# A change to a kernel

A Trainium2 kernel in Tile for eight cores. Each change is traced through the code before it is run; then its result is given, and at the end why.

## The inputs

From the reference program:

~~~python
D_MODEL = 1024
BATCH = 1
SEQ = 512
DEPTH = 2
HEAD_DIM = 64
N_EVEN = (DEPTH + 1) // 2
N_ODD = DEPTH // 2
NORM_EPS = 1e-6
D_FF = ((8 * D_MODEL // 3 + 255) // 256) * 256
POOL_WINDOWS = (2, 4, 8, 16)
POOL_GROUPS = len(POOL_WINDOWS)
POOL_WIDTH = D_MODEL // 4
POOL_GC = POOL_WIDTH // POOL_GROUPS
ATTN_Q_HEADS = (3 * D_MODEL // 4) // HEAD_DIM
ATTN_KV_HEADS = ATTN_Q_HEADS // 3
GQA_GROUP = ATTN_Q_HEADS // ATTN_KV_HEADS
WINDOW = 128
ATTN_BLOCK = 128
ROPE_THETA = 10000.0
EVEN_IN = POOL_WIDTH + (ATTN_Q_HEADS + 2 * ATTN_KV_HEADS) * HEAD_DIM
EVEN_MIX = POOL_WIDTH + ATTN_Q_HEADS * HEAD_DIM
CONV_CH = D_MODEL // 2
CONV_K = 31
SSM_INNER = D_MODEL
SSM_HEAD_DIM = 64
SSM_HEADS = SSM_INNER // SSM_HEAD_DIM
SSM_GROUPS = 4
SSM_STATE = 128
SSM_CONV = 4
SSM_CHUNK = 128
SSM_XBC = SSM_INNER + 2 * SSM_GROUPS * SSM_STATE
ODD_IN = 2 * CONV_CH + SSM_INNER + SSM_XBC + 2 * SSM_HEADS
ODD_MIX = CONV_CH + SSM_INNER
~~~

## The kernel

This version passes the check below. Parts that the changes do not touch are left out, as marked.

~~~python
import numpy as np
import concourse.bass as bass
from concourse import mybir
BF = mybir.dt.bfloat16
F32 = mybir.dt.float32
I32 = mybir.dt.int32
AF = mybir.ActivationFunctionType
OP = mybir.AluOpType
AX = mybir.AxisListType
GROUPS = [list(range(8))]
P = 128
D = 1024
EPS = 1e-6
# ... lines 14 to 35 left out
def _tables():
# ... lines 37 to 39 left out
    cos = np.tile(np.cos(ang).T, (4, 1)).astype(np.float32)
    sin = np.tile(np.sin(ang).T, (4, 1)).astype(np.float32)
    t["kcs"] = np.stack([cos, sin], 1)
    q = np.zeros((2, P, 2, 2, P), np.float32)
    mask = np.zeros((2, P, 2, 384), np.float32)
    for par in range(2):
        for b in range(2):
            tok = _own_tokens(b, par)
            q[par, :, b, 0] = cos[:, tok] * 0.125
            q[par, :, b, 1] = sin[:, tok] * 0.125
            keys = 128 * b + np.arange(384)
            mask[par, :, b] = np.where(np.abs(tok[:, None] - keys[None]) <= 128, 0.0, NEG)
    t["qcs"] = q
    t["mask"] = mask
    rot = np.zeros((P, P), np.float32)
    for base in (0, 64):
        for i in range(32):
            rot[base + 32 + i, base + i] = -1.0
            rot[base + i, base + 32 + i] = 1.0
    t["rot"] = rot
    pm = np.zeros((4, 2, P, 2, 3, P), np.float32)
    for g, w in enumerate((2, 4, 8, 16)):
# ... lines 62 to 66 left out
        for par in range(2):
            for b in range(2):
                cols = full[128 * b:128 * b + 384][:, _own_tokens(b, par)]
                pm[g, par, :, b] = cols.reshape(3, P, P).transpose(1, 0, 2)
    t["pm"] = pm
    k = np.arange(P)
    tri = np.stack([(k[:, None] <= k[None]), (k[:, None] >= k[None])], 1).astype(np.float32)
    t["tri"] = tri
    t["trineg"] = np.where(tri > 0, 0.0, NEG).astype(np.float32)
    t["ident2"] = np.tile(np.eye(64, dtype=np.float32), (2, 1))
    t["ident"] = np.eye(P, dtype=np.float32)
# ... lines 78 to 84 stand in the diff
    nc = tc.nc
    V, A, G, T, SY = nc.vector, nc.scalar, nc.gpsimd, nc.tensor, nc.sync
    out = outs[0]
    import ml_dtypes
    tabs = _tables()
    def inline(name, arr, dt):
        a = arr.astype(ml_dtypes.bfloat16) if dt == BF else arr.astype(np.float32)
        return nc.inline_tensor(np.ascontiguousarray(a), name="tab_" + name)
# ... lines 93 to 96 left out
    W = es.enter_context(tc.sbuf_pool(name="w", bufs=1))
    EV = contextlib.ExitStack()
    X = es.enter_context(tc.sbuf_pool(name="x", bufs=2))
    TMP = es.enter_context(tc.sbuf_pool(name="tmp", bufs=2))
    E_ = EV.enter_context(tc.sbuf_pool(name="even", bufs=1))
    cur = [W]
    PGU = es.enter_context(tc.psum_pool(name="pgu", bufs=3))
    PDN = es.enter_context(tc.psum_pool(name="pdn", bufs=3))
    PSM = es.enter_context(tc.psum_pool(name="psm", bufs=2))
    def wtile(shape, dt, name):
        return cur[0].tile(shape, dt, name=name, tag=name)
    def load(name, shape, dt, src, eng=SY):
# ... lines 109 to 117 stand in the diff
    def release(n, after=None):
# ... lines 119 to 126 stand in the diff
        return t
    xtok = []
    for b in range(2):
        t = wtile([32, D], BF, f"xtok{b}")
        dma(t[:], ins["x"][0, bass.ds(pid * 32 + 256 * b, 32), :])
        xtok.append(t)
    ident = load("ident", [P, P], BF, inline("ident", tabs["ident"], BF)[:])
    nwr = load("nwr", [96, P], BF, ins["norm_w"].rearrange("l n (j p) -> (l n j) p", p=P))
    ffw = {}
    def load_ffn(l, i):
        t = W.tile([P, 8704], BF, name=f"fw{l}{i}", tag=f"fw{i}")
        for k, n in enumerate(("ffn_w_gate", "ffn_w_up")):
            w = ins[n][l, i].rearrange("(j p) f -> p j f", p=P)
            for hh in range(2):
                o = k * 2816 + hh * 1408
                dma(t[:, o:o + 1408].rearrange("p (j f) -> p j f", j=4), w[:, 4 * hh:4 * hh + 4])
        wd = t[:, 5632:8704].rearrange("p (c d) -> p c d", c=3)
        dma(wd[:, 0, :], ins["ffn_w_down"][l, i, 0:128, :])
        dma(wd[:, 1, :], ins["ffn_w_down"][l, i, 128:256, :])
        dma(wd[0:96, 2, :], ins["ffn_w_down"][l, i, 256:352, :])
        ffw[(l, i)] = t
    load_ffn(0, 0)
    release(100)
    ones = wtile([P, P], BF, "ones")
    V.memset(ones[:], 1.0 / 1024.0)
    onesc = wtile([64, 64], BF, "onesc")
# ... lines 153 to 158 stand in the diff
    V.tensor_copy(out=nwh[:].rearrange("p n j -> p (n j)"), in_=pnw[:])
    for n in (1, 5, 7, 11):
        V.tensor_scalar(out=nwh[:, n, :], in0=nwh[:, n, :], scalar1=0.5, scalar2=None, op0=OP.mult)
    ww = wtile([P, 5, 8], F32, "ww")
    nwp = nwh[:].rearrange("p (k two) j -> p k two j", two=2)
    V.tensor_tensor(out=ww[:], in0=nwp[:, 0:5, 1, :], in1=nwp[:, 1:6, 0, :], op=OP.mult)
    cur[0] = E_
    evw = ins["ev_w_in"][0].rearrange("(j p) c -> p j c", p=P)
    wkk = wtile([P, 8, 128], BF, "wkk")
    wvu = wtile([P, 8, 128], BF, "wvu")
    for h in range(2):
        dma(wkk[:, :, h * 64:h * 64 + 64], evw[:, :, bass.ds(grp * 64 + 1024, 64)])
    dma(wvu[:, :, 0:64], evw[:, :, bass.ds(grp * 64 + 1280, 64)])
    dma(wvu[:, :, 64:128], evw[:, :, bass.ds(grp * 64, 64)])
    wq = wtile([P, 8, 192], BF, "wq")
    dma(wq[:, 0:4], evw[:, 0:4, bass.ds(grp * 192 + 256, 192)])
    dma(wq[:, 4:8], evw[:, 4:8, bass.ds(grp * 192 + 256, 192)])
    rot = load("rot", [P, P], BF, inline("rot", tabs["rot"], BF)[:])
    kcs = load("kcs", [P, 2, 512], BF, inline("kcs", tabs["kcs"], BF)[:])
    qcs = wtile([P, 2, 2, P], F32, "qcs")
    dma(qcs[:], inline("qcs", tabs["qcs"].reshape(2, P, -1), F32)[bass.ds(par, 1)].rearrange("o p (b c t) -> (o p) b c t", b=2, c=2))
    pm = wtile([P, 2, 3, P], BF, "pm")
    dma(pm[:], inline("pm", tabs["pm"].reshape(8, P, -1), BF)[bass.ds(pid, 1)].rearrange("o p (b c t) -> (o p) b c t", b=2, c=3))
    mask = wtile([P, 2, 384], BF, "mask")
    dma(mask[:], inline("mask", tabs["mask"].reshape(2, P, -1), BF)[bass.ds(par, 1)].rearrange("o p (b k) -> (o p) b k", b=2))
    sinkb = load("sinkb", [P, 3], BF, ins["ev_sink"][0:1, :].broadcast_to([P, 3]))
    poolw = load("poolw", [64, 64], BF, ins["ev_pool_w"][0, 0])
    pscale = load("pscale", [64, 1], BF, ins["ev_pool_scale"].rearrange("o c -> c o"))
    wo = wtile([P, 2, D], BF, "wo")
    dma(wo[:, 0, :], ins["ev_w_out"][0, bass.ds(grp * 192 + 256, 128), :])
    dma(wo[0:64, 1, :], ins["ev_w_out"][0, bass.ds(grp * 192 + 384, 64), :])
    dma(wo[64:128, 1, :], ins["ev_w_out"][0, bass.ds(grp * 64, 64), :])
    n_even = len(pending)
    load_ffn(0, 1)
    cur[0] = W
    keep, pending[:] = list(pending), []
    odw = ins["od_w_in"][0].rearrange("(j p) c -> p j c", p=P)
    rows = wtile([32, P], BF, "rows")
    V.memset(rows[:], 0.0)
    cw = ins["ssm_conv_w"][0]
    cb = ins["ssm_conv_b"]
    for s, off in enumerate((pid * 128, grp * 128 + 1024, grp * 128 + 1536)):
        dma(rows[4 * s:4 * s + 4, :], cw[:, bass.ds(off, 128)])
        dma(rows[12 + s:13 + s, :], cb[:, bass.ds(off, 128)])
    dwr = wtile([16, P], BF, "dwr")
    V.memset(dwr[:], 0.0)
    dwsrc = ins["cv_dw_w"][0]
    dma(dwr[0:15, :], dwsrc[0:30, :].rearrange("(i t) c -> i (t c)", t=2))
    dma(dwr[15:16, 0:64], dwsrc[30:31, :])
    vrow = wtile([32, P], BF, "vrow")
    V.memset(vrow[:], 0.0)
    dma(vrow[0:8, :], ins["ssm_norm_w"].rearrange("o (r p) -> (o r) p", p=P))
    dma(vrow[8:16, 0:64], ins["cv_ln_g"].rearrange("o (r p) -> (o r) p", p=64))
    dma(vrow[16:24, 0:64], ins["cv_ln_b"].rearrange("o (r p) -> (o r) p", p=64))
    dma(vrow[24:25, 0:64], ins["cv_dw_b"][:, :])
    alog = load("alog", [P, 2, 2], BF, ins["ssm_A_log"][0:1].broadcast_to([P, 2, 2]))
    dtb = load("dtb", [P, 2, 2], BF, ins["ssm_dt_bias"][0:1].broadcast_to([P, 2, 2]))
    dsk = wtile([P, 1], BF, "dsk")
    for h in range(2):
        dma(dsk[64 * h:64 * h + 64, :], ins["ssm_D"][0:1, h:h + 1].broadcast_to([64, 1]))
    tri = load("tri", [P, 2, P], F32, inline("tri", tabs["tri"], F32)[:])
    trib = load("trib", [P, 2, P], BF, inline("trib", tabs["tri"], BF)[:])
    identf = load("identf", [4, 4], F32, inline("identf", tabs["ident"][:4, :4], F32)[:])
    trineg = load("trineg", [P, 2, P], BF, inline("trineg", tabs["trineg"], BF)[:])
    ident2 = load("ident2", [P, 64], BF, inline("ident2", tabs["ident2"], BF)[:])
    n_small = len(pending)
    wab = wtile([P, 8, 128], BF, "wab")
    dma(wab[:, :, 0:64], odw[:, :, bass.ds(pid * 64, 64)])
    dma(wab[:, :, 64:128], odw[:, :, bass.ds(pid * 64 + 512, 64)])
    wz = wtile([P, 8, 128], BF, "wz")
    wxbc = wtile([P, 8, 3, 128], BF, "wxbc")
    for hh in range(2):
        js = slice(4 * hh, 4 * hh + 4)
        dma(wz[:, js], odw[:, js, bass.ds(pid * 128 + 1024, 128)])
        dma(wxbc[:, js, 0, :], odw[:, js, bass.ds(pid * 128 + 2048, 128)])
        dma(wxbc[:, js, 1, :], odw[:, js, bass.ds(grp * 128 + 3072, 128)])
        dma(wxbc[:, js, 2, :], odw[:, js, bass.ds(grp * 128 + 3584, 128)])
    wdt = wtile([P, 8, 4], BF, "wdt")
    dma(wdt[:, :, 0:2], odw[:, :, bass.ds(pid * 2 + 4096, 2)])
    dma(wdt[:, :, 2:4], odw[:, :, bass.ds(pid * 2 + 4112, 2)])
    odd_pending, pending[:] = list(pending), keep
    odo = wtile([P, 12, D], BF, "odo")
    odo_y, odo_g = odo[:, 0:8], odo[:, 8:12]
    def load_odo():
        for r in range(12):
            lo = 512 + r * 128 if r < 8 else (r - 8) * 128
            dma(odo[:, r, :], ins["od_w_out"][0, lo:lo + 128, :])
    def alltoall(dst, src, pattern, stream):
        with tc.collective(replica_groups=GROUPS, shared_outs=[dst], sems=1, stream=stream) as cc:
# ... lines 248 to 433 stand in the diff
            mm(pp[:64, :], VU[:, b + kb, 64:128], pm[:, b, kb, :], kb == 0, kb == 2)
        pl = TMP.tile([64, P], BF, name="pl", tag="pl")
        V.tensor_copy(out=pl[:], in_=pp[:64, :])
# ... lines 437 to 442 stand in the diff
            lo = 64 * (h % 2)
            mm(sc[:], Q[b][h // 2][lo:lo + 64, :], KT[lo:lo + 64, b * 128:b * 128 + 384], True, False)
            mm(sc[:], ident[:], mask[:, b, :], False, True)
            mx = TMP.tile([P, 1], F32, name="mx", tag="mx")
            V.tensor_reduce(out=mx[:], in_=sc[:], axis=AX.X, op=OP.max)
            ng = TMP.tile([P, 1], F32, name="ng", tag="ng")
            V.tensor_scalar(out=ng[:], in0=mx[:], scalar1=sinkf[:, h:h + 1], scalar2=-1.0, op0=OP.max, op1=OP.mult)
            pr = TMP.tile([P, 384], BF, name="pr", tag="prb")
            dn = TMP.tile([P, 1], F32, name="dnm", tag="dnm")
            A.activation(pr[:], sc[:], AF.Exp, bias=ng[:], accum_out=dn[:])
            es_ = TMP.tile([P, 1], F32, name="es", tag="es")
            A.activation(es_[:], sinkf[:, h:h + 1], AF.Exp, bias=ng[:])
# ... lines 455 to 464 stand in the diff
            if kb == 1:
                A.activation(pt[:], pts[kb][:], AF.Copy)
            else:
                V.tensor_copy(out=pt[:], in_=pts[kb][:])
            mm(po[:64], VU[:, b + kb, 0:64], pt[:], kb == 0, kb == 2)
# ... lines 470 to 475 stand in the diff
            ps = PDN.tile([P, 4, P], F32, name="eo", tag="dn")
            for jj in range(4):
                for c in range(2):
                    mm(ps[:, jj, :], wov[:, c, 4 * jq + jj, :], mix[:, c, :], c == 0, c == 1)
            o = snd[:, :, 4 * jq:4 * jq + 4, :].rearrange("p s j t -> p j s t")
            i = ps[:].rearrange("p j (s t) -> p j s t", s=8)
            if jq:
                V.tensor_copy(out=o, in_=i)
            else:
# ... lines 485 to 530 stand in the diff
    GT = wtile([P, 544], BF, "GT")
    V.memset(GT[:], 0.0)
    XP = wtile([P, 3, 516], BF, "XP")
    V.memset(XP[:], 0.0)
    ZS = wtile([P, 512], BF, "ZS")
    dtr = wtile([P, 4, 4], F32, "dtr")
    def odd_in(b):
        xb = xn[b]
        ps = PGU.tile([P, 2, 256], F32, name="oab", tag="gu")
        for i, w in enumerate((wab, wz)):
            for j in range(8):
                mm(ps[:, i, :], w[:, j, :], xb[:, :, j, :], j == 0, j == 7)
        th = TMP.tile([64, 256], BF, name="th", tag="th")
        A.activation(th[:], ps[64:128, 0, :], AF.Tanh, scale=0.5)
        c0 = 15 + 256 * b
        V.scalar_tensor_tensor(out=GT[0:64, c0:c0 + 256], in0=th[:], scalar=1.0, in1=ps[0:64, 0, :], op0=OP.add, op1=OP.mult)
        V.scalar_tensor_tensor(out=GT[64:128, c0 - 1:c0 + 255], in0=th[:], scalar=1.0, in1=ps[0:64, 0, :], op0=OP.add, op1=OP.mult)
        A.activation(ZS[:, b * 256:b * 256 + 256], ps[:, 1, :], AF.Silu)
        for s in range(3):
            p2 = PGU.tile([P, 256], F32, name="oxb", tag="gu")
            for j in range(8):
                mm(p2[:], wxbc[:, j, s, :], xb[:, :, j, :], j == 0, j == 7)
            V.tensor_copy(out=XP[:, s, 2 + b * 256:258 + b * 256], in_=p2[:])
        pd = PSM.tile([P, 2, 4], F32, name="pd", tag="sm")
        pdt = PSM.tile([4, 256], F32, name="pdt", tag="sm")
        for j in range(8):
            mm(pdt[:], wdt[:, j, :], xb[:, :, j, :], j == 0, j == 7)
        dtT = TMP.tile([4, 256], F32, name="dtT", tag="dtT")
        V.tensor_copy(out=dtT[:], in_=pdt[:])
        for i in range(2):
            mm(pd[:, i, :], dtT[:, i * 128:i * 128 + 128], identf[:], True, True)
        V.tensor_tensor(out=dtr[:, 2 * b:2 * b + 2, :], in0=pd[:], in1=dtbf[:].unsqueeze(1).to_broadcast([P, 2, 4]), op=OP.add)
    for b in range(2):
        odd_in(b)
    pc = PDN.tile([P, 512], F32, name="pc", tag="dn")
    for i in range(16):
        mm(pc[:64, :], DW[:, i, :], GT[:, 2 * i:2 * i + 512], i == 0, i == 15)
    cvs = wtile([64, 8, 2, 32], BF, "cvs")
    A.activation(cvs[:].rearrange("p s b t -> p b s t"), pc[:64, :].rearrange("p (b s t) -> p b s t", b=2, s=8), AF.Identity, bias=vec[0:64, 72:73])
    cvr = wtile([64, 8, 64], BF, "cvr")
    alltoall(cvr[:], cvs[:].rearrange("p s b t -> p s (b t)"), "R p S f -> S p R f", "s0")
    XBC = [wtile([P, 512], BF, f"xbc{s}") for s in range(3)]
    for s in range(3):
        ps = PGU.tile([P, 512], F32, name="c4", tag="gu")
        for k in range(4):
            mm(ps[:], CW[:, 4 * s + k, :], XP[:, s, k:k + 512], k == 0, k == 3)
        A.activation(XBC[s][:], ps[:], AF.Silu, bias=vec[:, 12 + s:13 + s])
# ... lines 578 to 580 left out
    A.preload_act_table_set("natural_log_exp_and_others")
    aneg = wtile([P, 2, 2], F32, "aneg")
    A.activation(aneg[:], alog[:], AF.Exp)
    V.tensor_scalar(out=aneg[:], in0=aneg[:], scalar1=-1.0, scalar2=None, op0=OP.mult)
    ab = t16("ab")
    V.scalar_tensor_tensor(out=ab[:], in0=dtr[:], scalar=-1.0, in1=dtr[:], op0=OP.mult, op1=OP.max)
    ex = t16("ex")
    A.activation(ex[:], ab[:], AF.Exp, scale=-1.0)
    ln = t16("ln")
    A.activation(ln[:], ex[:], AF.Ln, bias=1.0)
    dt = t16("dt")
    V.scalar_tensor_tensor(out=dt[:], in0=dtr[:], scalar=0.0, in1=ln[:], op0=OP.max, op1=OP.add)
    av = t16("av")
    V.tensor_tensor(out=av[:], in0=dt[:], in1=aneg[:].rearrange("p d h -> p (d h)").unsqueeze(1).to_broadcast([P, 4, 4]), op=OP.mult)
    ahi = t16("ahi", BF)
    V.tensor_copy(out=ahi[:], in_=av[:])
    alo = t16("alo", BF)
    V.tensor_tensor(out=alo[:], in0=av[:], in1=ahi[:], op=OP.subtract)
    nhi = t16("nhi", BF)
    V.tensor_scalar(out=nhi[:], in0=ahi[:], scalar1=-1.0, scalar2=None, op0=OP.mult)
    nlo = t16("nlo", BF)
    V.tensor_scalar(out=nlo[:], in0=alo[:], scalar1=-1.0, scalar2=None, op0=OP.mult)
# ... lines 603 to 607 left out
    V.tensor_copy(out=tot[:], in_=pa[:, 0])
    dec = t16("dec")
    V.tensor_tensor(out=dec[:], in0=tot[:], in1=pa[:, 1], op=OP.subtract)
    A.activation(dec[:], dec[:], AF.Exp)
    V.tensor_tensor(out=dec[:], in0=dec[:], in1=dt[:], op=OP.mult)
# ... lines 613 to 625 left out
        V.tensor_tensor(out=Xdt[:, d], in0=xv4, in1=dt[:, :, 2 * d:2 * d + 2].unsqueeze(3).to_broadcast([P, 4, 2, 64]), op=OP.mult)
        V.tensor_tensor(out=Xst[:, :, d], in0=xv4, in1=dec[:, :, 2 * d:2 * d + 2].unsqueeze(3).to_broadcast([P, 4, 2, 64]), op=OP.mult)
    pcb = PDN.tile([P, 4, P], F32, name="pcb", tag="dn")
    for c in range(4):
        mm(pcb[:, c, :], BT[:, c * 128:c * 128 + 128], CT[:, c * 128:c * 128 + 128], True, True)
    CBT = wtile([P, 4, P], BF, "CBT")
    A.activation(CBT[:], pcb[:], AF.Copy)
    pst = [PDN.tile([P, 2, 2, P], F32, name="pst", tag="dn") for _ in range(2)]
    for c in range(4):
        mm(pst[c // 2][:, c % 2].rearrange("p d q -> p (d q)"), Btok[:, c, :], Xst[:, c].rearrange("p d h q -> p (d h q)"), True, True)
    prev = wtile([P, 2, 4, P], F32, "prev")
    prevb = wtile([P, 2, 4, P], BF, "prevb")
    for d in range(2):
        order = (0, 1, 2) if d == 0 else (3, 2, 1)
        step = 1 if d == 0 else -1
        for n, c in enumerate(order):
            st = pst[c // 2][:, c % 2, d, :]
            if n == 0:
                V.tensor_copy(out=prev[:, d, c + step, :], in_=st)
            else:
                for h in range(2):
                    V.scalar_tensor_tensor(out=prev[:, d, c + step, 64 * h:64 * h + 64], in0=prev[:, d, c, 64 * h:64 * h + 64], scalar=cdk[:, c, 2 * d + h:2 * d + h + 1], in1=st[:, 64 * h:64 * h + 64], op0=OP.mult, op1=OP.add)
        lo = 1 if d == 0 else 0
        V.tensor_copy(out=prevb[:, d, lo:lo + 3, :], in_=prev[:, d, lo:lo + 3, :])
    ML, CS = {}, {}
    for d in range(2):
        for h in range(2):
            col = 2 * d + h
            pl = PGU.tile([P, 4, P], F32, name="pl", tag="gu")
            for c in range(4):
                mm(pl[:, c, :], ahi[:, c, col:col + 1].to_broadcast([P, P]), trib[:, d, :], True, False)
                mm(pl[:, c, :], alo[:, c, col:col + 1].to_broadcast([P, P]), trib[:, d, :], False, True)
            ee = TMP.tile([P, 512], BF, name="ee", tag="ee")
            A.activation(ee[:], pl[:].rearrange("p c l -> p (c l)"), AF.Exp)
# ... lines 660 to 662 left out
            pl2 = PGU.tile([P, 4, P], F32, name="pl2", tag="gu")
            for c in range(4):
                mm(pl2[:, c, :], ahi[:, c, col:col + 1].to_broadcast([P, P]), trib[:, d, :], True, False)
                mm(pl2[:, c, :], alo[:, c, col:col + 1].to_broadcast([P, P]), trib[:, d, :], False, False)
                mm(pl2[:, c, :], trib[:, d, :], nhi[:, c, col:col + 1].to_broadcast([P, P]), False, False)
                mm(pl2[:, c, :], trib[:, d, :], nlo[:, c, col:col + 1].to_broadcast([P, P]), False, False)
                mm(pl2[:, c, :], ident[:], trineg[:, d, :], False, True)
            le = TMP.tile([P, 512], BF, name="le", tag="le")
            A.activation(le[:], pl2[:].rearrange("p c l -> p (c l)"), AF.Exp)
# ... lines 672 to 674 left out
    py = PSM.tile([P, 512], F32, name="py2", tag="sm")
    for c in range(4):
        cs_ = slice(c * 128, c * 128 + 128)
        mm(py[:, cs_], DS[:], xT[:, cs_], True, False)
        for h in range(2):
            o = py[64 * h:64 * h + 64, cs_]
            for d in range(2):
                if (d == 0 and c > 0) or (d == 1 and c < 3):
                    mm(o, prevb[:, d, c, 64 * h:64 * h + 64], CS[d, h][:, cs_], False, False)
                mm(o, Xdt[:, d, c, h, :], ML[d, h][:, c, :], False, d == 1)
    ysn = wtile([P, 8, 2, 32], BF, "ysn")
    V.tensor_tensor(out=ysn[:].rearrange("p s b t -> p b s t"), in0=py[:].rearrange("p (b s t) -> p b s t", b=2, s=8), in1=ZS[:].rearrange("p (b s t) -> p b s t", b=2, s=8), op=OP.mult)
    yrc = wtile([P, 8, 64], BF, "yrc")
    alltoall(yrc[:], ysn[:].rearrange("p s b t -> p s (b t)"), "R p S f -> S p R f", "s1")
    pmu = PSM.tile([P, 64], F32, name="pmu", tag="sm")
    for r in range(8):
        mm(pmu[:64, :], onesc[:], cvr[:, r, :], r == 0, r == 7)
    xc = wtile([64, 8, 64], F32, "xc")
# ... lines 693 to 700 stand in the diff
    xcv = xc[:].rearrange("p (r two) t -> p two r t", two=2)
    for two in range(2):
        A.activation(GP[64 * two:64 * two + 64], xcv[:, two], AF.Silu)
    sqy = wtile([P, 8, 64], BF, "sqy")
# ... lines 705 to 713 stand in the diff
    for j in range(8):
        for r in range(4):
# ... lines 716 to 731 stand in the diff
            og = W.tile([P, 8704], BF, name="og1", tag="fw0")[0:32, 0:8192].rearrange("p (r d) -> p r d", r=8)
        else:
# ... lines 734 to 736 stand in the diff
~~~

## The check

Each version is built for the chip and then run in the instruction-level simulator with its race detector on. The run must end, and the outputs must be finite and agree with the reference within bounds. A version can fail by a data race, a semaphore race, a deadlock, NaN or inf, wrong values, a read of memory that it has not written, or a refusal by the build. The simulator fills memory that was never written with NaN and refuses most reads of bytes that still belong to an earlier tile. Tile gives a tile its slot at its first write; tiles of one tag take their slots in the order in which the code first writes them, while other ready work may be reordered; a deadlock over slots is found when the kernel is built.

## Change 1, to the kernel above

~~~diff
--- before.py
+++ after.py
@@ -78,7 +78,9 @@
     return t
 def kernel(tc, ins, outs):
     import contextlib
+    E = mybir.EngineType
     with contextlib.ExitStack() as es:
+        es.enter_context(tc.manual_schedule(engines={E.PE, E.DVE, E.Activation}))
         _body(tc, ins, outs, es)
 def _body(tc, ins, outs, es):
     import contextlib
@@ -109,9 +111,15 @@
         t = wtile(shape, dt, name)
         eng.dma_start(out=t[:], in_=src)
         return t
+    last = [None]
     def mm(o, l, r, start, stop, **k):
-        return T.matmul(o, lhsT=l, rhs=r, start=start, stop=stop, **k)
+        last[0] = T.matmul(o, lhsT=l, rhs=r, start=start, stop=stop, **k)
+        return last[0]
+    def tr(o, i, idn):
+        last[0] = T.transpose(o, i, idn)
+        return last[0]
     pending = []
+    clk = {"pe": 0.0, "dma": 0.0}
     def dma(o, i):
         pending.append((o, i))
     SYNC = mybir.DependencyInfo(mybir.DependencyClass.Sync, mybir.DependencyReason.DATA)
@@ -119,8 +127,44 @@
         for _ in range(min(n, len(pending))):
             o, i = pending.pop(0)
             d = SY.dma_start(out=o, in_=i)
+            size = 1
+            for k in o.shape:
+                size *= k
+            clk["dma"] = max(clk["dma"], clk["pe"]) + max(0.1, size * 2 / 330e3)
             if after is not None:
                 tc.add_manual_dep(d.ins, after.ins.name, SYNC, reason="load pacing")
+    def need(tile):
+        while any(o.tensor is tile.tensor for o, _ in pending):
+            release(1, last[0])
+    def pace():
+        while pending and last[0] is not None and clk["dma"] <= clk["pe"] + 0.2:
+            release(1, last[0])
+    def run(threads):
+        state = [[g, clk["pe"], 1, None] for g in threads]
+        recent = None
+        while state:
+            best = None
+            for st in state:
+                if st[3] is not None and not st[3]():
+                    continue
+                start = max(clk["pe"], st[1])
+                key = (round(start, 3), -st[2], st is not recent, st[1])
+                if best is None or key < best[0]:
+                    best = (key, st)
+            assert best is not None
+            st = best[1]
+            clk["pe"] = max(clk["pe"], st[1])
+            try:
+                dur, lat, prio, cond = next(st[0])
+            except StopIteration:
+                state.remove(st)
+                continue
+            clk["pe"] += dur
+            st[1], st[2], st[3] = clk["pe"] + lat, prio, cond
+            recent = st
+            pace()
+    def seg(dur, lat=0.0, prio=0, cond=None):
+        return dur, lat, prio, cond
     def load(name, shape, dt, src):
         t = wtile(shape, dt, name)
         dma(t[:], src)
@@ -153,6 +197,8 @@
     V.memset(onesc[:], 1.0 / 512.0)
     onesf = wtile([P, P], F32, "onesf")
     V.memset(onesf[:], 1.0)
+    epsr = wtile([1, 64], F32, "epsr")
+    V.memset(epsr[:], EPS)
     pnw = PSM.tile([P, 96], BF, name="pnw", tag="sm")
     T.transpose(pnw[:], nwr[:], ident[:96, :96])
     nwh = wtile([P, 12, 8], F32, "nwh")
@@ -248,186 +294,229 @@
             (recv,) = cc.sems
             inc = cc.remote_dma_broadcast_einops(dst, src, remote_sem=recv, rearrange=pattern)
             cc.wait_inc(recv, inc, acquire=[dst])
+        clk["dma"] = max(clk["dma"], clk["pe"]) + 2.0
     def allgather(dst, src, pattern, stream):
         with tc.collective(replica_groups=GROUPS, shared_outs=[dst], sems=1, stream=stream) as cc:
             (recv,) = cc.sems
             inc = cc.remote_dma_broadcast_einops(dst, src, remote_sem=recv, repeat=pattern)
             cc.wait_inc(recv, inc, acquire=[dst])
-    def rstd(sq, n=8, ones_t=None, np_=P, width=32):
+    def sumsq(sq, eps, n=8, ones_t=None, np_=P, width=32):
         ps = PSM.tile([P, 64], F32, name="st", tag="sm")
         o = ones if ones_t is None else ones_t
         w_ = (slice(0, np_), slice(0, width))
+        mm(ps[w_], onesf[0:1, :np_], eps[0:1, 0:width], True, False)
         for j in range(n):
-            mm(ps[w_], o[:np_, :np_], sq[:np_, j, :], j == 0, j == n - 1)
-        r = TMP.tile([P, 64], F32, name="r", tag="r")
-        ms = TMP.tile([P, 64], F32, name="ms", tag="ms")
-        V.tensor_scalar(out=ms[w_], in0=ps[w_], scalar1=EPS, scalar2=None, op0=OP.add)
-        y = TMP.tile([P, 64], F32, name="y", tag="y")
-        V.tensor_scalar(out=y[w_].bitcast(I32), in0=ms[w_].bitcast(I32), scalar1=-0.5, scalar2=float(0x5F3759DF), op0=OP.mult, op1=OP.add)
-        for it in range(2):
-            a = TMP.tile([P, 64], F32, name="na", tag="na")
-            V.scalar_tensor_tensor(out=a[w_], in0=y[w_], scalar=-0.5, in1=y[w_], op0=OP.mult, op1=OP.mult)
-            V.tensor_tensor(out=a[w_], in0=a[w_], in1=ms[w_], op=OP.mult)
-            o_ = r if it else TMP.tile([P, 64], F32, name="y1", tag="y1")
-            V.scalar_tensor_tensor(out=o_[w_], in0=a[w_], scalar=1.5, in1=y[w_], op0=OP.add, op1=OP.mult)
-            y = o_
+            mm(ps[w_], o[:np_, :np_], sq[:np_, j, :], False, j == n - 1)
+        return ps
+    def rsq(ps, np_=P, width=32, r=None):
+        w_ = (slice(0, np_), slice(0, width))
+        def t(name):
+            return TMP.tile([P, 64], F32, name=name, tag=name)[w_]
+        y, yq, b, c, d = t("y"), t("yq"), t("nb"), t("ncc"), t("nd")
+        r = t("r") if r is None else r
+        V.tensor_scalar(out=y.bitcast(I32), in0=ps[w_].bitcast(I32), scalar1=-0.5, scalar2=float(0x5F3759DF), op0=OP.mult, op1=OP.add)
+        V.tensor_tensor(out=b, in0=ps[w_], in1=y, op=OP.mult)
+        V.tensor_scalar(out=yq, in0=y, scalar1=0.375, scalar2=None, op0=OP.mult)
+        V.tensor_tensor(out=c, in0=b, in1=y, op=OP.mult)
+        V.scalar_tensor_tensor(out=d, in0=c, scalar=-10.0 / 3.0, in1=c, op0=OP.add, op1=OP.mult)
+        V.scalar_tensor_tensor(out=r, in0=d, scalar=5.0, in1=yq, op0=OP.add, op1=OP.mult)
         return r
     def bc_t(w, t):
         return w.unsqueeze(2).to_broadcast([P, 8, t])
     def bc_j(r, n=8):
         return r.unsqueeze(1).to_broadcast([r.shape[0], n, r.shape[1]])
     def gather(snd, b):
-        xn = X.tile([P, 8, 8, 32], BF, name="xn", tag=f"xn{b}", bufs=1)
-        allgather(xn[:], snd, "R p j t -> S p R j t", f"s{b}")
-        return xn
-    def prenorm_send(x, nidx, b):
+        xg = X.tile([P, 8, 8, 32], BF, name="xn", tag=f"xn{b}", bufs=1)
+        allgather(xg[:], snd, "R p j t -> S p R j t", f"s{b}")
+        return xg
+    def square(x):
         sq = TMP.tile([P, 8, 32], BF, name="sq", tag="sq")
-        A.activation(sq[:], x[:], AF.Square)
-        xw = TMP.tile([P, 8, 32], F32, name="xw", tag="xw")
-        V.tensor_tensor(out=xw[:], in0=x[:], in1=bc_t(nwh[:, nidx, :], 32), op=OP.mult)
-        r = rstd(sq)
-        snd = TMP.tile([P, 8, 32], BF, name="agsnd", tag=f"agsnd{b}", bufs=2)
-        V.tensor_tensor(out=snd[:], in0=xw[:], in1=bc_j(r[:, 0:32]), op=OP.mult)
-        return gather(snd[:], b)
+        A.activation(sq[:], x, AF.Square)
+        return sq
+    def tile32(name):
+        return TMP.tile([P, 8, 32], F32, name=name, tag=name)
     def send_scale(x, b):
-        sq = TMP.tile([P, 8, 32], BF, name="sq", tag="sq")
-        A.activation(sq[:], x[:], AF.Square)
-        r = rstd(sq)
+        ps = sumsq(square(x), epsr)
         rs = TMP.tile([P, 32], F32, name="rs", tag=f"rs{b}")
-        V.tensor_copy(out=rs[:], in_=r[:, 0:32])
+        rsq(ps, r=rs[:])
         ra = X.tile([P, 8, 32], F32, name="ra", tag=f"ra{b}")
         allgather(ra[:], rs[:], "R p t -> S p R t", f"r{b}")
-        return ra
-    def postnorm(m, x, nidx, b):
-        sq = TMP.tile([P, 8, 32], BF, name="sq", tag="sq")
-        A.activation(sq[:], m, AF.Square)
-        mw = TMP.tile([P, 8, 32], F32, name="mw", tag="mw")
+        ex = X.tile([P, 32], F32, name="epsx", tag=f"epsx{b}")
+        V.tensor_scalar(out=ex[0:1, :], in0=ps[0:1, 0:32], scalar1=EPS, scalar2=None, op0=OP.mult)
+        return ra, ex
+    def postnorm(m, nidx, b, eps):
+        sq = square(m)
+        mw = tile32("mw")
         V.tensor_tensor(out=mw[:], in0=m, in1=bc_t(nwh[:, nidx, :], 32), op=OP.mult)
-        r = rstd(sq)
-        t = TMP.tile([P, 8, 32], F32, name="t", tag="t")
-        V.tensor_tensor(out=t[:], in0=mw[:], in1=bc_j(r[:, 0:32]), op=OP.mult)
+        yield seg(0.86, 0.4, 1)
+        r = rsq(sumsq(sq, eps))
+        t = tile32("t")
+        V.tensor_tensor(out=t[:], in0=mw[:], in1=bc_j(r), op=OP.mult)
         xo = X.tile([P, 8, 32], F32, name="xs", tag=f"xs{b}")
-        V.tensor_tensor(out=xo[:], in0=t[:], in1=x[:], op=OP.add)
-        return xo
-    def into_ffn(m, x, nidx, b):
-        sq = TMP.tile([P, 8, 32], BF, name="sq", tag="sq")
-        A.activation(sq[:], m, AF.Square)
-        mww = TMP.tile([P, 8, 32], F32, name="mww", tag="mww")
+        V.tensor_tensor(out=xo[:], in0=t[:], in1=x[b][:], op=OP.add)
+        x[b] = xo
+    def into_mixer(m, nidx, b, eps):
+        yield from postnorm(m, nidx, b, eps)
+        sq = square(x[b][:])
+        xw = tile32("xw")
+        V.tensor_tensor(out=xw[:], in0=x[b][:], in1=bc_t(nwh[:, nidx + 1, :], 32), op=OP.mult)
+        yield seg(0.3, 2.5, 1)
+        r = rsq(sumsq(sq, epsr))
+        snd = TMP.tile([P, 8, 32], BF, name="agsnd", tag=f"agsnd{b}", bufs=2)
+        V.tensor_tensor(out=snd[:], in0=xw[:], in1=bc_j(r), op=OP.mult)
+        xn[b] = gather(snd[:], b)
+        yield seg(0.3, 4.2, 0)
+    def into_ffn(m, nidx, b, eps, first=0.86):
+        sq = square(m)
+        mww, mw, xw = tile32("mww"), tile32("mw"), tile32("xw")
         V.tensor_tensor(out=mww[:], in0=m, in1=bc_t(ww[:, nidx // 2, :], 32), op=OP.mult)
-        xw = TMP.tile([P, 8, 32], F32, name="xw", tag="xw")
-        V.tensor_tensor(out=xw[:], in0=x[:], in1=bc_t(nwh[:, nidx + 1, :], 32), op=OP.mult)
-        mw = TMP.tile([P, 8, 32], F32, name="mw", tag="mw")
         V.tensor_tensor(out=mw[:], in0=m, in1=bc_t(nwh[:, nidx, :], 32), op=OP.mult)
-        r = rstd(sq)
-        t = TMP.tile([P, 8, 32], F32, name="t", tag="t")
-        V.tensor_tensor(out=t[:], in0=mww[:], in1=bc_j(r[:, 0:32]), op=OP.mult)
+        yield seg(first, 0.4, 1)
+        ps = sumsq(sq, eps)
+        V.tensor_tensor(out=xw[:], in0=x[b][:], in1=bc_t(nwh[:, nidx + 1, :], 32), op=OP.mult)
+        r = rsq(ps)
+        t = tile32("t")
+        V.tensor_tensor(out=t[:], in0=mww[:], in1=bc_j(r), op=OP.mult)
         snd = TMP.tile([P, 8, 32], BF, name="agsnd", tag=f"agsnd{b}", bufs=2)
         V.tensor_tensor(out=snd[:], in0=t[:], in1=xw[:], op=OP.add)
-        xn = gather(snd[:], b)
-        t2 = TMP.tile([P, 8, 32], F32, name="t2", tag="t2x")
-        V.tensor_tensor(out=t2[:], in0=mw[:], in1=bc_j(r[:, 0:32]), op=OP.mult)
+        xg = gather(snd[:], b)
+        t2 = tile32("t2x")
+        V.tensor_tensor(out=t2[:], in0=mw[:], in1=bc_j(r), op=OP.mult)
         xo = X.tile([P, 8, 32], F32, name="xs", tag=f"xs{b}")
-        V.tensor_tensor(out=xo[:], in0=t2[:], in1=x[:], op=OP.add)
-        return xo, (xn, send_scale(xo, b))
-    def ffn(b, key, xr, loads=(0, 0, 0, 0, 0, 0, 0)):
-        xn, ra = xr
+        V.tensor_tensor(out=xo[:], in0=t2[:], in1=x[b][:], op=OP.add)
+        x[b] = xo
+        yield seg(0.3, 2.9, 1)
+        xn[b] = (xg, *send_scale(xo[:], b))
+        yield seg(0.3, 2.5, 0)
+    def ffn(b, key):
+        xg, ra, epsx = xn[b]
         fw = ffw[key]
-        assert not any(o.tensor is fw.tensor for o, _ in pending), key
+        need(fw)
         rb = ra[:].rearrange("p r t -> p (r t)")
         h = X.tile([P, 3, 256], BF, name="h", tag="h")
         for f in range(3):
             M = MS[f]
-            ps = PGU.tile([P, 2, 256], F32, name="gu", tag="gu")
+            pgu = [PGU.tile([P, 256], F32, name="gu", tag="gu") for g in range(2)]
             for g in range(2):
                 for j in range(8):
                     o = g * 2816 + j * 352 + f * 128
-                    k = mm(ps[:, g, :], fw[:, o:o + 128], xn[:, :, j, :], j == 0, j == 7)
-            gr = TMP.tile([P, 256], F32, name="gr", tag="gr")
-            V.tensor_tensor(out=gr[:M], in0=ps[:M, 0, :], in1=rb[:M], op=OP.mult)
-            sg = TMP.tile([P, 256], BF, name="sg", tag="sg")
-            A.activation(sg[:M], gr[:M], AF.Silu)
-            ur = TMP.tile([P, 256], BF, name="ur", tag="ur")
-            V.tensor_tensor(out=ur[:M], in0=ps[:M, 1, :], in1=rb[:M], op=OP.mult)
-            V.tensor_tensor(out=h[:M, f, :], in0=sg[:M], in1=ur[:M], op=OP.mult)
-            release(loads[f], k)
+                    mm(pgu[g][:], fw[:, o:o + 128], xg[:, :, j, :], j == 0, j == 7)
+                if g == 0:
+                    gr = TMP.tile([P, 256], F32, name="gr", tag="gr")
+                    V.tensor_tensor(out=gr[:M], in0=pgu[0][:M], in1=rb[:M], op=OP.mult)
+                    sg = TMP.tile([P, 256], BF, name="sg", tag="sg")
+                    A.activation(sg[:M], gr[:M], AF.Silu)
+                else:
+                    V.tensor_tensor(out=h[:M, f, :], in0=sg[:M], in1=pgu[1][:M], op=OP.mult)
+                yield seg(0.86)
         snd = X.tile([P, 8, 8, 32], BF, name="rssnd", tag=f"rssnd{b}", bufs=1)
         wdv = fw[:, 5632:8704].rearrange("p (c j q) -> p c j q", c=3, j=8)
-        for jp in range(4):
-            ps = PDN.tile([P, 2, 256], F32, name="dn", tag="dn")
+        pd = [None] * 4
+        def down(jp, fs):
             for jj in range(2):
-                for f in range(3):
+                for f in fs:
                     M = MS[f]
-                    k = mm(ps[:, jj, :], wdv[:M, f, 2 * jp + jj, :], h[:M, f, :], f == 0, f == 2)
-            o = snd[:, :, 2 * jp:2 * jp + 2, :].rearrange("p s j t -> p j s t")
-            i = ps[:].rearrange("p j (s t) -> p j s t", s=8)
-            if jp == 3:
+                    mm(pd[jp][:, jj, :], wdv[:M, f, 2 * jp + jj, :], h[:M, f, :], f == 0 and jj == 0, f == 2 and jj == 1)
+        def evict(jp, jj, eng):
+            o = snd[:, :, 2 * jp + jj[0]:2 * jp + jj[-1] + 1, :].rearrange("p s j t -> p j s t")
+            i = pd[jp][:, jj[0]:jj[-1] + 1].rearrange("p j (s t) -> p j s t", s=8)
+            if eng is V:
                 V.tensor_copy(out=o, in_=i)
             else:
                 A.activation(o, i, AF.Copy)
-            release(loads[3 + jp], k)
+        for jp in range(3):
+            pd[jp] = PDN.tile([P, 2, 256], F32, name="dn", tag="dn")
+            down(jp, (0, 1))
+            yield seg(0.43)
+        for jp in range(3):
+            down(jp, (2,))
+            evict(jp, (0, 1), A if jp != 1 else V)
+            yield seg(0.22)
+        pd[3] = PDN.tile([P, 2, 256], F32, name="dn", tag="dn")
+        down(3, (0, 1, 2))
+        evict(3, (0,), A)
+        evict(3, (1,), V)
         rcv = X.tile([P, 8, 256], BF, name="rsrcv", tag=f"rsrcv{b}", bufs=1)
         alltoall(rcv[:], snd[:].rearrange("p s j t -> p s (j t)"), "R p S f -> S p R f", f"s{b}")
+        yield seg(0.65, 2.9, 1)
         pm_ = PSM.tile([P, 8, 32], F32, name="sum", tag="sm")
         for r in range(8):
             mm(pm_[:].rearrange("p j t -> p (j t)"), ident[:], rcv[:, r, :], r == 0, r == 7)
-        return pm_[:]
+        return pm_[:], epsx
     x = []
     for b in range(2):
         pt = PSM.tile([P, 8, 32], BF, name="xt", tag="sm")
         xv = xtok[b][:].rearrange("t (j p) -> t j p", j=8)
         for j in range(8):
-            T.transpose(pt[:, j, :], xv[:, j, :], ident[:32, :32])
+            tr(pt[:, j, :], xv[:, j, :], ident[:32, :32])
         xs = X.tile([P, 8, 32], F32, name="xs", tag=f"xs{b}")
         V.tensor_copy(out=xs[:], in_=pt[:])
         x.append(xs)
     xn = [None, None]
-    for b in range(2):
+    def begin(b):
         snd = TMP.tile([P, 8, 32], BF, name="agsnd", tag=f"agsnd{b}", bufs=2)
         V.tensor_tensor(out=snd[:], in0=x[b][:], in1=bc_t(nwh[:, 0, :], 32), op=OP.mult)
-        xn[b] = (gather(snd[:], b), send_scale(x[b], b))
-    for b in range(2):
-        m = ffn(b, (0, 0), xn[b], (2, 2, 2, 1, 1, 1, 0) if b == 0 else (2, 2, 2, 1, 1, 1, 0))
-        x[b] = postnorm(m, x[b], 1, b)
-        xn[b] = prenorm_send(x[b], 2, b)
+        xg = gather(snd[:], b)
+        yield seg(0.1, 0.4, 1)
+        xn[b] = (xg, *send_scale(x[b][:], b))
+        yield seg(0.3, 3.0, 0)
+        m, eps = yield from ffn(b, (0, 0))
+        yield from into_mixer(m, 1, b, eps)
     cur[0] = E_
     pscf = wtile([64, 1], F32, "pscf")
-    V.tensor_copy(out=pscf[:], in_=pscale[:])
     sinkf = wtile([P, 3], F32, "sinkf")
-    V.tensor_copy(out=sinkf[:], in_=sinkb[:])
     KT = wtile([P, 512], BF, "KT")
     VU = wtile([P, 4, 128], BF, "VU")
     Q = [[wtile([P, P], BF, f"q{b}0"), wtile([64, P], BF, f"q{b}1")] for b in range(2)]
-    def rope(o, ps, n, cos, sin, width):
-        raw = TMP.tile([P, 256], BF, name="raw", tag="raw")
-        A.activation(raw[:n, :width], ps, AF.Copy)
-        pr = PSM.tile([P, 256], F32, name="pr", tag="sm")
-        mm(pr[:n, :width], rot[:n, :n], raw[:n, :width], True, True)
-        t1 = TMP.tile([P, 256], F32, name="t1", tag="t1")
-        V.tensor_tensor(out=t1[:n, :width], in0=ps, in1=cos, op=OP.mult)
-        t2 = TMP.tile([P, 256], F32, name="t2", tag="t2")
-        V.tensor_tensor(out=t2[:n, :width], in0=pr[:n, :width], in1=sin, op=OP.mult)
-        V.tensor_tensor(out=o, in0=t1[:n, :width], in1=t2[:n, :width], op=OP.add)
+    done = set()
     def even_in(b):
         xb = xn[b]
-        ps = PGU.tile([P, 2, 256], F32, name="kv", tag="gu")
-        for i, w in enumerate((wkk, wvu)):
-            for j in range(8):
-                k = mm(ps[:, i, :], w[:, j, :], xb[:, :, j, :], j == 0, j == 7)
-            release(2, k)
-        rope(KT[:, b * 256:b * 256 + 256], ps[:, 0, :], P, kcs[:, 0, b * 256:b * 256 + 256], kcs[:, 1, b * 256:b * 256 + 256], 256)
+        for t in (wkk, wvu, wq, rot, kcs, qcs):
+            need(t)
+        raws = []
+        def raw(ps, n, width):
+            r = TMP.tile([P, 256], BF, name="raw", tag="raw", bufs=3)
+            A.activation(r[:n, :width], ps, AF.Copy)
+            return r
+        def rope(o, ps, r, n, cos, sin, width):
+            pr = PSM.tile([P, 256], F32, name="pr", tag="sm")
+            mm(pr[:n, :width], rot[:n, :n], r[:n, :width], True, True)
+            t1 = TMP.tile([P, 256], F32, name="t1", tag="t1")
+            V.tensor_tensor(out=t1[:n, :width], in0=ps, in1=cos, op=OP.mult)
+            t2 = TMP.tile([P, 256], F32, name="t2", tag="t2")
+            V.tensor_tensor(out=t2[:n, :width], in0=pr[:n, :width], in1=sin, op=OP.mult)
+            V.tensor_tensor(out=o, in0=t1[:n, :width], in1=t2[:n, :width], op=OP.add)
+        pk, pv = [PGU.tile([P, 256], F32, name="kv", tag="gu") for _ in range(2)]
+        for j in range(8):
+            mm(pk[:], wkk[:, j, :], xb[:, :, j, :], j == 0, j == 7)
+        rk = raw(pk[:], P, 256)
+        yield seg(0.86)
+        for j in range(8):
+            mm(pv[:], wvu[:, j, :], xb[:, :, j, :], j == 0, j == 7)
         vu = TMP.tile([P, 256], BF, name="vu", tag="vu")
-        A.activation(vu[:], ps[:, 1, :], AF.Copy)
-        pt = PSM.tile([P, 2, 128], BF, name="vt", tag="sm")
-        for i in range(2):
-            T.transpose(pt[:, i, :], vu[:, i * 128:i * 128 + 128], ident[:])
-        V.tensor_copy(out=VU[:, 2 * b:2 * b + 2, :], in_=pt[:])
+        A.activation(vu[:], pv[:], AF.Copy)
+        yield seg(0.86)
         pq = PGU.tile([P, 2, P], F32, name="pq", tag="gu")
         for i, (lo, n) in enumerate(((0, 128), (128, 64))):
             for j in range(8):
                 mm(pq[:n, i, :], wq[:, j, lo:lo + n], xb[:, :, j, bass.ds(ppar * 16, 16)], j == 0, j == 7)
+        rq = [raw(pq[:n, i, :], n, P) for i, n in enumerate((128, 64))]
+        yield seg(1.0)
+        rope(KT[:, b * 256:b * 256 + 256], pk[:], rk, P, kcs[:, 0, b * 256:b * 256 + 256], kcs[:, 1, b * 256:b * 256 + 256], 256)
+        pt = PSM.tile([P, 2, 128], BF, name="vt", tag="sm")
+        for i in range(2):
+            tr(pt[:, i, :], vu[:, i * 128:i * 128 + 128], ident[:])
+        V.tensor_copy(out=VU[:, 2 * b:2 * b + 2, :], in_=pt[:])
         for i, n in enumerate((128, 64)):
-            rope(Q[b][i][:], pq[:n, i, :], n, qcs[:n, b, 0, :], qcs[:n, b, 1, :], P)
+            rope(Q[b][i][:], pq[:n, i, :], rq[i], n, qcs[:n, b, 0, :], qcs[:n, b, 1, :], P)
+        done.add(f"in{b}")
+        yield seg(0.5, 1.5, 0, lambda: {"in0", "in1"} <= done and (b == 0 or "attn0" in done))
     def even_attn(b):
+        for t in (pm, mask, sinkb, poolw, pscale, wo):
+            need(t)
+        if b == 0:
+            V.tensor_copy(out=pscf[:], in_=pscale[:])
+            V.tensor_copy(out=sinkf[:], in_=sinkb[:])
         mix = X.tile([P, 2, P], BF, name="mix", tag="mix")
         pp = PSM.tile([P, P], F32, name="pp", tag="sm")
         for kb in range(3):
@@ -437,6 +526,7 @@
         py = PSM.tile([P, P], F32, name="py", tag="sm")
         mm(py[:64, :], poolw[:], pl[:], True, True)
         V.tensor_scalar(out=mix[64:128, 1, :], in0=py[:64, :], scalar1=pscf[:], scalar2=None, op0=OP.mult)
+        pns = []
         pts = [PDN.tile([P, 3, P], BF, name="pts", tag="dn") for _ in range(3)]
         for h in range(3):
             sc = PGU.tile([P, 384], F32, name="sc", tag="gu")
@@ -455,10 +545,14 @@
             V.tensor_tensor(out=dn[:], in0=dn[:], in1=es_[:], op=OP.add)
             rd = TMP.tile([P, 1], F32, name="rd", tag="rd")
             V.reciprocal(out=rd[:], in_=dn[:])
-            pn = TMP.tile([P, 384], BF, name="pn", tag="pn")
+            pn = TMP.tile([P, 384], BF, name="pn", tag="pn", bufs=3)
             V.tensor_scalar(out=pn[:], in0=pr[:], scalar1=rd[:], scalar2=None, op0=OP.mult)
+            pns.append(pn)
+            yield seg(0.33, 0.0, 1)
+        for h in range(3):
             for kb in range(3):
-                T.transpose(pts[kb][:, h, :], pn[:, kb * 128:kb * 128 + 128], ident[:])
+                tr(pts[kb][:, h, :], pns[h][:, kb * 128:kb * 128 + 128], ident[:])
+            yield seg(0.2, 0.5, 1)
         po = PSM.tile([P, 3, P], F32, name="po", tag="sm")
         for kb in range(3):
             pt = TMP.tile([P, 3, P], BF, name="pt", tag="pt")
@@ -470,6 +564,7 @@
         V.tensor_copy(out=mix[0:64, 0, :], in_=po[:64, 0, :])
         A.activation(mix[64:128, 0, :], po[:64, 1, :], AF.Copy)
         V.tensor_copy(out=mix[0:64, 1, :], in_=po[:64, 2, :])
+        yield seg(0.6, 0.6, 1)
         snd = X.tile([P, 8, 8, 16], BF, name="essnd", tag=f"essnd{b}", bufs=1)
         wov = wo[:].rearrange("p c (j q) -> p c j q", j=8)
         for jq in range(2):
@@ -485,46 +580,54 @@
                 A.activation(o, i, AF.Copy)
         rcv = X.tile([P, 8, 8, 16], BF, name="esrcv", tag=f"esrcv{b}", bufs=1)
         alltoall(rcv[:].rearrange("p r j t -> p r (j t)"), snd[:].rearrange("p s j t -> p s (j t)"), "R p S f -> S p R f", f"s{b}")
+        done.add(f"attn{b}")
+        yield seg(1.0, 2.6, 1)
         pm_ = PSM.tile([P, 8, 2, 16], F32, name="esum", tag="sm")
         for q in range(2):
             for g in range(4):
                 mm(pm_[:, :, q, :], ident[:], rcv[:, 2 * g + q, :, :], g == 0, g == 3)
         return pm_[:].rearrange("p j q t -> p j (q t)")
-    for b in range(2):
-        even_in(b)
     load_ffn(1, 0)
     pending.extend(odd_pending)
     load_odo()
-    for b in range(2):
-        m = even_attn(b)
-        x[b], xn[b] = into_ffn(m, x[b], 3, b)
-    for b in range(2):
-        m = ffn(b, (0, 1), xn[b], (4, 4, 4, 3, 3, 3, 0))
-        x[b], xn[b] = into_ffn(m, x[b], 5, b)
-    cur[0] = W
-    pt = PSM.tile([P, 128], BF, name="vt1", tag="sm")
-    T.transpose(pt[:, 0:32], rows[:], ident[:32, :32])
-    T.transpose(pt[:, 32:48], dwr[:], ident[:16, :16])
-    T.transpose(pt[:, 48:80], vrow[:], ident[:32, :32])
-    vec = wtile([P, 80], F32, "vec")
-    V.tensor_copy(out=vec[:], in_=pt[:, 0:80])
-    CW = wtile([P, 12, P], BF, "CW")
-    V.tensor_tensor(out=CW[:], in0=ident[:].unsqueeze(1).to_broadcast([P, 12, P]), in1=vec[:, 0:12].unsqueeze(2).to_broadcast([P, 12, P]), op=OP.mult)
-    DW = wtile([P, 16, 64], BF, "DW")
-    dwh = wtile([P, 16], F32, "dwh")
-    V.tensor_scalar(out=dwh[:], in0=vec[:, 32:48], scalar1=0.5, scalar2=None, op0=OP.mult)
-    V.tensor_tensor(out=DW[:], in0=ident2[:].unsqueeze(1).to_broadcast([P, 16, 64]), in1=dwh[:].unsqueeze(2).to_broadcast([P, 16, 64]), op=OP.mult)
-    dskf = wtile([P, 1], F32, "dskf")
-    V.tensor_copy(out=dskf[:], in_=dsk[:])
-    DS = wtile([P, P], BF, "DS")
-    V.tensor_scalar(out=DS[:], in0=ident[:], scalar1=dskf[:], scalar2=None, op0=OP.mult)
-    dtbf = wtile([P, 4], F32, "dtbf")
-    V.tensor_copy(out=dtbf[:], in_=dtb[:].rearrange("p a b -> p (a b)"))
-    load_ffn(1, 1)
-    for b in range(2):
-        m = ffn(b, (1, 0), xn[b], (2, 2, 2, 1, 1, 1, 1))
-        x[b] = postnorm(m, x[b], 7, b)
-        xn[b] = prenorm_send(x[b], 8, b)
+    def first(b):
+        yield from begin(b)
+        yield from even_in(b)
+        m = yield from even_attn(b)
+        yield from into_ffn(m, 3, b, epsr, 0.5)
+        m, eps = yield from ffn(b, (0, 1))
+        yield from into_ffn(m, 5, b, eps)
+        done.add(f"f01{b}")
+        if b:
+            odd_prep()
+            load_ffn(1, 1)
+        m, eps = yield from ffn(b, (1, 0))
+        yield from into_mixer(m, 7, b, eps)
+    def odd_prep():
+        nonlocal vec, CW, DW, DS, dtbf
+        for t in (rows, dwr, vrow, dsk, dtb, ident2):
+            need(t)
+        cur[0] = W
+        pt = PSM.tile([P, 128], BF, name="vt1", tag="sm")
+        T.transpose(pt[:, 0:32], rows[:], ident[:32, :32])
+        T.transpose(pt[:, 32:48], dwr[:], ident[:16, :16])
+        T.transpose(pt[:, 48:80], vrow[:], ident[:32, :32])
+        vec = wtile([P, 80], F32, "vec")
+        V.tensor_copy(out=vec[:], in_=pt[:, 0:80])
+        CW = wtile([P, 12, P], BF, "CW")
+        V.tensor_tensor(out=CW[:], in0=ident[:].unsqueeze(1).to_broadcast([P, 12, P]), in1=vec[:, 0:12].unsqueeze(2).to_broadcast([P, 12, P]), op=OP.mult)
+        DW = wtile([P, 16, 64], BF, "DW")
+        dwh = wtile([P, 16], F32, "dwh")
+        V.tensor_scalar(out=dwh[:], in0=vec[:, 32:48], scalar1=0.5, scalar2=None, op0=OP.mult)
+        V.tensor_tensor(out=DW[:], in0=ident2[:].unsqueeze(1).to_broadcast([P, 16, 64]), in1=dwh[:].unsqueeze(2).to_broadcast([P, 16, 64]), op=OP.mult)
+        dskf = wtile([P, 1], F32, "dskf")
+        V.tensor_copy(out=dskf[:], in_=dsk[:])
+        DS = wtile([P, P], BF, "DS")
+        V.tensor_scalar(out=DS[:], in0=ident[:], scalar1=dskf[:], scalar2=None, op0=OP.mult)
+        dtbf = wtile([P, 4], F32, "dtbf")
+        V.tensor_copy(out=dtbf[:], in_=dtb[:].rearrange("p a b -> p (a b)"))
+    vec = CW = DW = DS = dtbf = None
+    run([first(0), first(1)])
     release(100)
     EV.close()
     cur[0] = es.enter_context(tc.sbuf_pool(name="odd", bufs=1, reuse_waits="tile"))
@@ -693,8 +796,8 @@
     V.tensor_tensor(out=xc[:], in0=cvr[:], in1=bc_j(pmu[:64, :]), op=OP.subtract)
     sqc = wtile([64, 8, 64], BF, "sqc")
     A.activation(sqc[:], xc[:], AF.Square)
-    rc = rstd(sqc, 8, onesc, 64, 64)
-    V.tensor_tensor(out=xc[:], in0=xc[:], in1=bc_j(rc[:64, 0:64]), op=OP.mult)
+    rc = rsq(sumsq(sqc, epsr, 8, onesc, 64, 64), 64, 64)
+    V.tensor_tensor(out=xc[:], in0=xc[:], in1=bc_j(rc), op=OP.mult)
     V.tensor_tensor(out=xc[:], in0=xc[:], in1=vec[0:64, 56:64].unsqueeze(2).to_broadcast([64, 8, 64]), op=OP.mult)
     V.tensor_tensor(out=xc[:], in0=xc[:], in1=vec[0:64, 64:72].unsqueeze(2).to_broadcast([64, 8, 64]), op=OP.add)
     GP = wtile([P, 4, 64], BF, "GP")
@@ -705,9 +808,9 @@
     A.activation(sqy[:], yrc[:], AF.Square)
     yw = wtile([P, 8, 64], F32, "yw")
     V.tensor_tensor(out=yw[:], in0=yrc[:], in1=bc_t(vec[:, 48:56], 64), op=OP.mult)
-    ry = rstd(sqy, 8, None, P, 64)
+    ry = rsq(sumsq(sqy, epsr, 8, None, P, 64), P, 64)
     YN = wtile([P, 8, 64], BF, "YN")
-    V.tensor_tensor(out=YN[:], in0=yw[:], in1=bc_j(ry[:, 0:64]), op=OP.mult)
+    V.tensor_tensor(out=YN[:], in0=yw[:], in1=bc_j(ry), op=OP.mult)
     po = PDN.tile([P, 8, 64], F32, name="po2", tag="dn")
     ogv = odo_g.rearrange("p r (j q) -> p r j q", j=8)
     oyv = odo_y.rearrange("p r (j q) -> p r j q", j=8)
@@ -716,16 +819,16 @@
             mm(po[:, j, :], ogv[:, r, j, :], GP[:, r, :], r == 0, False)
         for r in range(8):
             mm(po[:, j, :], oyv[:, r, j, :], YN[:, r, :], False, r == 7)
-    for b in range(2):
-        x[b], xn[b] = into_ffn(po[:, :, 32 * b:32 * b + 32], x[b], 9, b)
-    for b in range(2):
-        m = ffn(b, (1, 1), xn[b])
-        x[b] = postnorm(m, x[b], 11, b)
+    def final(b):
+        yield from into_ffn(po[:, :, 32 * b:32 * b + 32], 9, b, epsr, 0.1)
+        m, eps = yield from ffn(b, (1, 1))
+        yield from postnorm(m, 11, b, eps)
         xb = TMP.tile([P, 8, 32], BF, name="xb", tag="xb")
         V.tensor_copy(out=xb[:], in_=x[b][:])
+        yield seg(0.3, 2.5, 1)
         pt = PSM.tile([32, 8, P], BF, name="ot", tag="sm")
         for j in range(8):
-            T.transpose(pt[:, j, :], xb[:, j, :], ident[:])
+            tr(pt[:, j, :], xb[:, j, :], ident[:])
         ot = W.tile([32, D], BF, name="ot", tag=f"xtok{b}")
         V.tensor_copy(out=ot[:].rearrange("t (j p) -> t j p", j=8), in_=pt[:])
         if b:
@@ -734,3 +837,5 @@
             og = W.tile([P, 12, D], BF, name="og0", tag="odo")[0:32, 0:8, :]
         allgather(og, ot[:], "R p d -> S p R d", f"s{b}")
         SY.dma_start(out=out[0, b * 256:b * 256 + 256, :].rearrange("(r t) d -> t r d", t=32), in_=og)
+        yield seg(0.5, 0, 1)
+    run([final(0), final(1)])
~~~

### Trace

1. Hunks, in order.
   - `kernel` enters `tc.manual_schedule` for PE, DVE and Activation.
   - `mm` and `tr` record `last[0]`. `release` gains a modelled clock. New are `need`, `pace`, `run` and `seg`.
   - `epsr` [1,64] F32 is added.
   - `rstd` becomes `sumsq` plus `rsq`, with eps entering through a K=1 matmul.
   - `send_scale` also returns `epsx`. Postnorm, mixer, ffn and even blocks become generators.
   - `ffn` uses one `gu` bank per half, drops `ur`, and keeps three `dn` tiles open. `pn` and `raw` get 3 bufs.
   - The odd set-up moves into `odd_prep`. The convolution norm, the SSM norm and the tail use the new helpers.

2. New names. `epsr` is memset beside `onesf`, before any generator runs. `onesf[0:1, :np_]` and `eps[0:1, 0:width]` are [1,128] and [1,32], both F32, at partition 0, giving [128,32]. For the convolution call they are [1,64] and [1,64]. `epsx` has only row 0 written, and only `eps[0:1, ...]` is read, so no unwritten byte is touched. `vec = CW = DW = DS = dtbf = None` precedes `run`, and `odd_prep` declares them `nonlocal`. It is called by thread 1 before `run` returns, so `odd_in` finds real tiles.

3. Values of `rsq`. The seed is y. Then b = ps·y, c = b·y, d = (c − 10/3)c, r = (d + 5)·0.375y = y(15 − 10c + 3c²)/8. That is the third-order step for the inverse square root; a seed error near 3% falls to about 1e-4. Each instruction has at most one PSUM input (`ps` with `y`). With `r=rs[:]` the shape is [128,32], equal to `w_`. The removed `EPS` add is replaced by the first matmul of `sumsq` with `start=True`; all later ones carry False, so they accumulate onto eps.

4. Does dropping `ur` lose a scale? Gate keeps `rb`; up does not, so `h` and the summed `m` are larger by 1/r per token. The following norm would need eps/r². `V.tensor_scalar(... in0=ps[0:1, 0:32], scalar1=EPS ...)` gives EPS·(mean square + EPS), which is EPS/r². The reduce-scatter returns the same 32 own tokens that `ps` described, and down is linear per token. The scale cancels, both in `postnorm` and in `into_ffn` after an ffn. After attention, `epsr` is passed, which is right there.

5. Accumulation in `down`. The tile [P,2,256] F32 is 2048 bytes, one bank. For jp=0: jj=0,f=0 has start; jj=0,f=1 adds; jj=1,f=0 has no start. The Trainium skill's PSUM page says a starting matmul clears the bits of the whole bank in the quadrants written, and a later one overwrites where the bit is clear. Columns 256–511 are still clear, so jj=1,f=0 overwrites and f=1 adds. Later `down(jp,(2,))` adds to both halves with no start, so nothing is wiped. A second start at jj=1 would have wiped jj=0; the condition `f == 0 and jj == 0` removes it. The two readers of `pd[3]`, ACT and DVE, share a bank; Tile serializes same-bank pairs of two engines.

6. Slots under fixed order: can a first write wait on a read that comes later on the same engine? Between the two threads, that requires tiles held over a yield.
   - `sm`: `m` is read by `square(m)` and the products before the first yield; `ps` of `sumsq` is consumed in its own segment. `pr`, `pt`, `po` and `esum` also end in their segment or its successor's opening lines without a yield between. None is held.
   - `gu`: in `ffn`, `pgu[0]` is read before its yield and `pgu[1]` is written only afterwards. In `even_in`, `pk`, `pv` and `pq` fill all three slots across yields.
   - `dn`: `pd[0..2]` fill all three across yields; so do `pts` in attention.
   The hazards are the last two kinds.

7. `run` decides them. The key is (start, −prio, not recent, ready). The segments of `even_in` and `ffn` have priority 0 and latency 0, so the running thread stays recent and wins ties. A priority-1 segment may cut in; once the cutter has a latency or has ended, the first thread goes on. Cutters during `even_in` are `into_mixer` segments, which use `sm` only. Attention is priority 1 and uses `gu` and `dn`, but its condition `{"in0", "in1"} <= done` excludes any open `even_in`.

8. Attention of thread 1 against the down phase of thread 0: does it cut in with `pd` open? Thread 1 becomes eligible when `done.add(f"attn0")` runs. From there thread 0 must pass latencies 2.6, 0.4, 2.9 and 2.5 plus segments, over 9 units, before its ffn, then six gate segments before `down`. Thread 1 needs about 0.99 + 3×0.7 + 1.2 + 1.0, near 5.3. It is over first. Attention of thread 0 runs while thread 1 is held by `"attn0" in done`. The gate and down segments of two ffns do not interleave, since both enter with priority 0 and the recent thread wins ties.

9. SBUF tags over yields. `sq`, `mw` and `mww` have two slots, and each thread holds at most one at a time; `sg` and `h` likewise. One thread can take two `sq` in turn while the other holds one for 2.5 units. The slot comes from a free pool, so the finished one serves. `pn` needs three and has three; `raw` needs rk plus two rq, also three.

10. Loads. `load_ffn(1, 0)` queues writes into tag `fw0` before the run, and `pace` may issue them before thread 1 has traced its `ffn(1, (0, 0))`. Is that a cycle? The release of the old `fw0` depends on all its accessors, so the DMA waits for those matmuls. Those need nothing behind that DMA: even weights and `fw1` of (0,1) precede it in `pending`. `need` drains in order before each use: `wkk` to `qcs`, `pm` to `wo`, `rows` to `ident2`, and `fw`. `release(100)` covers the remaining odd weights and (1,1), appended by `load_ffn(1, 1)`.

11. Key order: `KT` and `VU` of both blocks are needed by each attention, columns b·128 to b·128+384; the condition on both `in` marks gives that. `pscf` and `sinkf` are written by b=0, which attention 1 must follow.

12. Tail. `po` has one `dn` slot and is read by both finals in their first segment. Final 0 yields with latency 0.4, and final 1 starts at once, so `po` is free before the first `pd`. `og0` and `og1` reuse `odo` and `fw0`, whose last readers are earlier.

13. Weighing. Nothing found fails on every schedule. The riskiest accesses are the three open `pd` tiles under a fixed PE order and the split accumulation groups; they are closed by the tie on `st is not recent` with the `attn0` condition, and by `f == 0 and jj == 0` together with `f == 2 and jj == 1`. What remains is builder behaviour under the manual order and the slot choice of step 9. The forecast is a pass.

Verdict before the run: it passes the check (chance of passing: 72 in 100).

### Result

The version passed the check.

## Why change 1 passed

A near version deadlocked:

~~~text
concourse.bass_interp.DeadlockException: Deadlock detected!
Tile eo_982 (needed by I-983, InstMatmult from kernel.py::116) is waiting for a slot of tag 'dn' of pool 'pdn' (bufs=3); all of that tag's slots are held by pts_923, pts_924, pts_925.
If the tiles on a line above must be live at the same time, raise bufs= for their tag or give some of them another tag.
Core 0, ins I-984, InstMatmult from kernel.py::116 deadlocked waiting for instruction I-983, InstMatmult from kernel.py::116 to start in instruction I-984
Core 0, ins I-985, InstMatmult from kernel.py::116 deadlocked waiting for instruction I-984, InstMatmult from kernel.py::116 to start in instruction I-985
[cut]
~~~

From that version to this one (the hunks that bear on the fault; one other is left out):

~~~diff
--- before.py
+++ after.py
@@ -565,5 +565,4 @@
         A.activation(mix[64:128, 0, :], po[:64, 1, :], AF.Copy)
         V.tensor_copy(out=mix[0:64, 1, :], in_=po[:64, 2, :])
-        done.add(f"attn{b}")
         yield seg(0.6, 0.6, 1)
         snd = X.tile([P, 8, 8, 16], BF, name="essnd", tag=f"essnd{b}", bufs=1)
@@ -582,4 +581,5 @@
         rcv = X.tile([P, 8, 8, 16], BF, name="esrcv", tag=f"esrcv{b}", bufs=1)
         alltoall(rcv[:].rearrange("p r j t -> p r (j t)"), snd[:].rearrange("p s j t -> p s (j t)"), "R p S f -> S p R f", f"s{b}")
+        done.add(f"attn{b}")
         yield seg(1.0, 2.6, 1)
         pm_ = PSM.tile([P, 8, 2, 16], F32, name="esum", tag="sm")
~~~

The fault of the near version lies at tag `dn`, which has three slots. Under `tc.manual_schedule` PE keeps the traced order, and `run` picks that order.

`pts` takes all three slots across yields, and block 1's attention may start only when `"attn0" in done`. In the printed code `done.add(f"attn{b}")` stands after both `eo` tiles are written, copied out and sent. Block 0's `eo` matmuls therefore precede block 1's transposes, and the `eo` readers need nothing from block 1.

The near version marks `attn0` before `yield seg(0.6, 0.6, 1)`. With that yield at time T, thread 0 is ready at T+0.6. Thread 1 is ready by then: its wait is 1.5 after `in1`, and block 0's attention, which needs `in1`, takes at least 3.69 up to T. It traces three score segments to T+0.99 and wins the ties at T+0.66 and T+0.99 as the recent thread. It traces the transposes of head 0 to T+1.19 and then waits until T+1.69, so thread 0 traces `eo` at T+1.19.

The message says the same: `eo_982` waits for a `dn` slot held by `pts_923`, `pts_924`, `pts_925`. The reads that free those are the copies of the finished `pts`, whose remaining transposes stand behind `eo` on PE.

The rule, from the check's text and the message: a first write by PE must not need a slot whose release waits for work that stands later in the fixed PE order.

The trace in hindsight. Step 8 comes nearest: it uses `attn0` as the gate and adds up model times. It compares block 1's attention only with thread 0's later `down` phase, never `eo` with `pts`, and does not say that the mark stands after `eo`; the pass was right with the main risk half closed.

False: step 6, "`pk`, `pv` and `pq` fill all three slots across yields": `pv` is copied to `vu` before its yield, so two are held, `pk` and `pq`. Step 7, "Attention is priority 1": its first segment enters at 0, from `seg(0.5, 1.5, 0, ...)`. Step 7's "priority 0 and latency 0" also fails for the last yields of `even_in` and `ffn`: they carry latencies 1.5 and 2.9, and that of `ffn` has priority 1.

Recounted and right: 5.29 units, and 8.4 of latency plus 1.1 of segments. The result settles for the simulator the builder doubts of steps 9 and 13; the chip was not run.

To carry over. When generators interleave under a fixed engine order, check at each point where a mark admits another thread that, while the admitted thread holds a tag full, the marking thread traces no first write to that tag before the reads that free it are traced.
